# A change to a kernel

A Trainium2 kernel in Tile for eight cores. Each change is traced through the code before it is run; then its result is given, and at the end why.

## The inputs

From the reference program:

~~~python
D_MODEL = 1024
BATCH = 1
SEQ = 1024
DEPTH = 1
CHUNK = 64
Q_BLOCK = 128
HEAD_DIM = 64
MIX_WIDTH = D_MODEL
A_WIDTH = MIX_WIDTH // 2
B_WIDTH = MIX_WIDTH - A_WIDTH
A_HEADS = A_WIDTH // HEAD_DIM
B_HEADS = B_WIDTH // HEAD_DIM
KV_LATENT = 128
IDX_HEADS = 4
IDX_DIM = 32
TOPK_MAX = 256
NUM_BUCKETS = 32
MAX_DISTANCE = 128
ROPE_BASE = 10000.0
RMS_EPS = 1e-6
GN_EPS = 1e-5
FFN_HIDDEN = ((-(-(8 * D_MODEL) // 3) + 255) // 256) * 256
IN_SIZES = [A_WIDTH, KV_LATENT, IDX_HEADS * IDX_DIM, IDX_DIM, IDX_HEADS,
            B_WIDTH, B_WIDTH, B_WIDTH, B_WIDTH]
IN_WIDTH = sum(IN_SIZES)
IN_OFFSETS = [int(o) for o in np.cumsum(IN_SIZES)[:-1]]
kernel_name = "hybrid_dsa_retention_chunk_causal"
_drawn_inputs = setup_float32
def setup_float32(seed: int = 0) -> dict:
    key = jax.random.key(0)
    ks = jax.random.split(key, 20)
    f32 = jnp.float32
    def nrm(k, shape, fan_in):
        return jax.random.normal(k, shape, f32) * fan_in ** -0.5
    def gain(k, shape):
        return 1.0 + 0.02 * jax.random.normal(k, shape, f32)
    return {
        "x": jax.random.normal(ks[0], (BATCH, SEQ, D_MODEL), f32),
        "norm1_w": gain(ks[1], (DEPTH, D_MODEL)),
        "w_in": nrm(ks[2], (DEPTH, D_MODEL, IN_WIDTH), D_MODEL),
        "q_norm_w": gain(ks[3], (DEPTH, HEAD_DIM)),
        "k_norm_w": gain(ks[4], (DEPTH, HEAD_DIM)),
        "kv_norm_w": gain(ks[5], (DEPTH, KV_LATENT)),
        "w_uk": nrm(ks[6], (DEPTH, KV_LATENT, HEAD_DIM), KV_LATENT),
        "w_uv": nrm(ks[7], (DEPTH, KV_LATENT, HEAD_DIM), KV_LATENT),
        "rel_bias": 0.1 * jax.random.normal(ks[8], (NUM_BUCKETS, A_HEADS), f32),
        "ret_gn_w": gain(ks[9], (DEPTH, B_WIDTH)),
        "ret_gn_b": 0.02 * jax.random.normal(ks[10], (DEPTH, B_WIDTH), f32),
        "w_out": nrm(ks[11], (DEPTH, MIX_WIDTH, D_MODEL), MIX_WIDTH),
        "norm2_w": gain(ks[12], (DEPTH, D_MODEL)),
        "w_gate": nrm(ks[13], (DEPTH, D_MODEL, FFN_HIDDEN), D_MODEL),
        "w_up": nrm(ks[14], (DEPTH, D_MODEL, FFN_HIDDEN), D_MODEL),
        "w_down": nrm(ks[15], (DEPTH, FFN_HIDDEN, D_MODEL), FFN_HIDDEN),
    }
def setup_float32(seed=0):
    import zlib
    import numpy as np
    out = dict(_drawn_inputs(seed))
    spreads = {}
    factors = {'q_norm_w': 8.0,
     'k_norm_w': 8.0,
     'kv_norm_w': 8.0,
     'rel_bias': 8.0,
     'ret_gn_w': 31.586,
     'ret_gn_b': 29.857,
     'norm2_w': 13.065}
    for name, (base, spread) in spreads.items():
        noise = np.random.default_rng([zlib.crc32(name.encode()), seed]).standard_normal(out[name].shape)
        drawn = base * np.exp(spread * noise) if base else spread * noise
        out[name] = __import__('jax').numpy.asarray(drawn.astype(out[name].dtype))
    for name, factor in factors.items():
        out[name] = (out[name] * factor).astype(out[name].dtype)
    return out
def setup_inputs():
    return {k: jnp.asarray(v).astype(jnp.bfloat16) for k, v in setup_float32(0).items()}
~~~

## The kernel

This version passes the check below. Parts that the changes do not touch are left out, as marked.

~~~python
import numpy as np
import ml_dtypes
import concourse.bass as bass
import concourse.tile as tile
from concourse import mybir
A = mybir.AluOpType
F = mybir.ActivationFunctionType
AX = mybir.AxisListType
f32 = mybir.dt.float32
bf16 = mybir.dt.bfloat16
RG = [list(range(8))]
EPS = 1e-6
GN_EPS = 1e-5
NEG = -1.0e30
BAD = -1.0e9
RAMP = 0.9e-24
NPASS = 9
NF = 2816
def input_shard_spec():
    return {"x": (None, ("core_a", "core_b", "hbm"), None)}
def _tables():
    p = np.arange(128)
# ... lines 23 to 49 left out
    ident = np.eye(128)
    i = np.arange(128)
    D = np.zeros((128, 8, 128))
    for h in range(8):
        D[:, h] = np.where(i[None] >= p[:, None], np.exp((i[None] - p[:, None]).clip(0) * lg[h]), 0) / 8.0
    QD = np.zeros((128, 4, 128))
    for pr in range(4):
# ... lines 57 to 69 left out
def kernel(tc, ins, outs):
    nc = tc.nc
    V, S, G, T, SP = nc.vector, nc.scalar, nc.gpsimd, nc.tensor, nc.sync
# ... lines 73 to 77 left out
    tb_d = nc.dram_tensor("t_bias", [8, 768], bf16, kind="Internal")
    w_in = ins["w_in"][0].rearrange("(k p) n -> p k n", p=128)
    w_out = ins["w_out"][0].rearrange("(k p) n -> p k n", p=128)
    w_g = ins["w_gate"][0].rearrange("(k p) n -> p k n", p=128)
    w_u = ins["w_up"][0].rearrange("(k p) n -> p k n", p=128)
    w_d = ins["w_down"][0].rearrange("(k p) n -> p k n", p=128)
    def bvec(name, n):
        ap = ins[name]
        return bass.AP(ap.tensor if hasattr(ap, "tensor") else ap, 0, [[0, 128], [1, n]])
    def dep(a, b, sync=True):
        tc.add_manual_dep(
            a.ins, b.ins.name,
            mybir.DependencyInfo(
                mybir.DependencyClass.Sync if sync else mybir.DependencyClass.NoSync,
                mybir.DependencyReason.DATA), reason="order")
    with tc.sbuf_pool(name="wbig", bufs=1) as WP, tc.sbuf_pool(name="per", bufs=1) as P, \
            tc.sbuf_pool(name="wk", bufs=2) as K, tc.psum_pool(name="ps", bufs=1) as PS:
        def pa(name):
            return PS.tile([128, 1024], f32, name=name, tag="A", bufs=2)
        def pb(name, shape, dt=f32):
            return PS.tile(shape, dt, name=name, tag="B", bufs=2)
        def pr_(name, shape, dt=f32):
            return PS.tile(shape, dt, name=name, tag="R", bufs=2)
        NT = [(0, 512), (512, 1024), (1024, 1536), (1536, 2048), (2048, 2560), (2560, 2816)]
        U0 = 45632
        O0 = U0 + 45056
        WIN = WP.tile([128, 8, 2852], bf16, name="WIN", offset=0)
        WOUT = WP.tile([128, 8, 1024], bf16, name="WOUT", offset=O0)
        WU = [WP.tile([128, 8, b - a], bf16, name="WU%d" % i, offset=U0 + i * 8192) for i, (a, b) in enumerate(NT)]
        WG = [WP.tile([128, 8, b - a], bf16, name="WG%d" % i, offset=i * 8192) for i, (a, b) in enumerate(NT)]
        WD = [WP.tile([128, min(4, 22 - 4 * j), 1024], bf16, name="WD%d" % j, offset=(j // 2) * 8192 + (U0 if j % 2 else 0))
              for j in range(6)]
        LB = WP.tile([128, 8, 1024], bf16, name="LB", offset=24576)
        PC = [(0, 512), (512, 768), (768, 1024)]
        EVO = [WP.tile([128, 8, b - a], bf16, name="EVO%d" % i, offset=O0 + a * 16) for i, (a, b) in enumerate(PC)]
        pid_sp = SP.partition_id()
        pid_v = V.partition_id()
        def rsq(out, in0, add, tmp, n=1):
            V.tensor_scalar(out=tmp, in0=in0, scalar1=add, scalar2=None, op0=A.add)
            G.tensor_tensor(out=out, in0=tmp, in1=mh[:, 0:n], op=A.pow)
        last = [None]
        def ld(out, in_, gate=None):
            d = SP.dma_start(out=out, in_=in_)
            if last[0] is not None:
                dep(d, last[0], False)
            if gate is not None:
                dep(d, gate)
            last[0] = d
            return d
        def ldw(src, a, b, gate=None):
            return ld(WIN[:, :, a:b], src[:, :, a:b], gate)
        x = P.tile([128, 1024], bf16, name="x")
        ld(x[:], ins["x"][0])
        cb = P.tile([128, 1792], bf16, name="cb")
        cbi = P.tile([128, 128], bf16, name="cbi")
        S.dma_start(out=cbi[:], in_=cb_d[:, 0:128])
        vec = P.tile([17, 128], bf16, name="vec")
        S.dma_start(out=vec[0:8, :], in_=ins["norm1_w"][0].rearrange("(k p) -> k p", p=128))
        S.dma_start(out=vec[16:17, :], in_=ins["kv_norm_w"][0:1, :])
        mh = P.tile([128, 8], f32, name="mh")
        V.memset(mh[:], -0.5)
        act0 = P.tile([128, 1], f32, name="act0")
        S.activation(out=act0[:], in_=mh[:, 0:1], func=F.Exp)
        ldw(w_in, 512, 804)
        ld(vec[8:16, :], ins["norm2_w"][0].rearrange("(k p) -> k p", p=128))
        wkv = P.tile([128, 128], bf16, name="wkv")
        ld(wkv[:, 0:64], ins["w_uk"][0])
        ld(wkv[:, 64:128], ins["w_uv"][0])
        knw = P.tile([128, 64], bf16, name="knw")
        ld(knw[:], bvec("k_norm_w", 64))
        rb = P.tile([32, 8], bf16, name="rb")
        ld(rb[:], ins["rel_bias"][:, :])
        oh = K.tile([32, 768], bf16, name="oh", tag="zf2")
        ld(oh[:], oh_d[:, :])
        ldw(w_in, 0, 512)
        qnw = P.tile([128, 64], bf16, name="qnw")
        ld(qnw[:], bvec("q_norm_w", 64))
        per = P.tile([128, 144], f32, name="per")
        ld(per[:], per_d[bass.ds(pid_sp * 128, 128), :])
        base = K.tile([128, 1024], f32, name="base", tag="sc")
        ld(base[:], base_d[bass.ds(pid_sp * 128, 128), :])
        ident = cbi[:]
        flip = cb[:, 128:256]
        Dt = cb[:, 256:1280]
        QDt = cb[:, 1280:1792]
        EVIK = P.tile([96, 15, 128], bf16, name="EVIK", tag="evik")
        EVK = P.tile([128, 15, 194], bf16, name="EVK", tag="evk")
        EVU = P.tile([128, 8, 256], bf16, name="EVU", tag="evu")
        wz = K.tile([128, 512], bf16, name="wz", tag="pe")
        V.memset(wz[:], 0.0)
        ones = P.tile([128, 8], bf16, name="ones")
# ... lines 169 to 171 left out
        skv = P.tile([128, 194], bf16, name="skv")
        kaug = P.tile([128, 128], bf16, name="kaug")
        qaug = P.tile([128, 8, 128], bf16, name="qaug")
# ... lines 175 to 180 left out
        junk = K.tile([128, 1024], bf16, name="junk", tag="junk", bufs=1)
        st = P.tile([128, 64], f32, name="st")
        pvec = pr_("pvec", [128, 17], bf16)
        T.transpose(pvec[:], vec[:], ident[0:17, 0:17])
        nv = P.tile([128, 17], f32, name="nv")
        V.tensor_copy(out=nv[:], in_=pvec[:])
# ... lines 187 to 189 left out
        hi = [P.tile([128, 2, 128], bf16, name="hi%d" % k) for k in range(4)]
        lo = [P.tile([128, 2, 128], bf16, name="lo%d" % k) for k in range(4)]
        for k in range(4):
            xtf = K.tile([128, 2, 128], f32, name="xtf", tag="rt%d" % (1 + k % 2))
# ... lines 194 to 196 left out
            V.tensor_tensor(out=lo[k][:], in0=xtf[:], in1=hi[k][:], op=A.subtract)
        S.activation(out=junk[:], in_=x[:], func=F.Square, scale=1.0 / 32, accum_out=st[:, 0:1])
        rstd = st[:, 1:2]
        epsv = st[:, 2:3]
        rsq(rstd, st[:, 0:1], EPS, st[:, 12:13])
        V.tensor_scalar(out=epsv, in0=st[:, 0:1], scalar1=EPS, scalar2=EPS, op0=A.add, op1=A.mult)
        def xs(k, both=True):
            return ([hi[k // 2][:, k % 2, :], lo[k // 2][:, k % 2, :]] if both else [hi[k // 2][:, k % 2, :]])
        def zmm(ps, a, b, both):
            for k in range(8):
                l = xs(k, both)
                for i, src in enumerate(l):
                    m = T.matmul(ps, lhsT=src, rhs=WIN[:, k, a:b], start=(k == 0 and i == 0), stop=(k == 7 and i == len(l) - 1))
                    if k == 0 and i == 0:
                        first = m
            return first
# ... lines 213 to 219 left out
        cth = P.tile([128, 2, 128], bf16, name="cth")
        S.activation(out=cth[:, 0, :], in_=pct[:], func=F.Copy, scale=nv[:, 16:17])
        V.scalar_tensor_tensor(out=cth[:, 1, :], in0=pct[:], scalar=nv[:, 16:17], in1=cth[:, 0, :], op0=A.mult, op1=A.subtract)
        ikaug = P.tile([128, 96], bf16, name="ikaug")
        S.activation(out=ikaug[:, 0:64].rearrange("p (a b) -> p a b", a=2), in_=zi[:, 128:160].unsqueeze(1).to_broadcast([128, 2, 32]),
                     func=F.Copy, scale=rstd)
        V.scalar_tensor_tensor(out=ikaug[:, 64:96], in0=zi[:, 128:160], scalar=rstd, in1=ikaug[:, 0:32], op0=A.mult, op1=A.subtract)
        pik = pr_("pik", [96, 128], bf16)
        T.transpose(pik[:], ikaug[:], ident)
        sik = P.tile([96, 128], bf16, name="sik")
        V.tensor_copy(out=sik[:], in_=pik[:])
# ... lines 231 to 233 left out
        csq = P.tile([128, 128], bf16, name="csq")
        S.activation(out=csq[:], in_=pct[:], func=F.Square, scale=128.0 ** -0.5)
        T.matmul(pkv[:, 128:129], lhsT=csq[:], rhs=ones[:, 0:1], start=True, stop=True)
        V.tensor_scalar(out=st[:, 4:5], in0=pkv[:, 128:129], scalar1=epsv, scalar2=EPS, op0=A.add, op1=A.mult)
        rsq(st[:, 5:6], pkv[:, 128:129], epsv, st[:, 13:14])
        S.activation(out=junk[:, 128:192], in_=pkv[:, 0:64], func=F.Square, scale=0.125, accum_out=st[:, 6:7])
        rsq(st[:, 8:9], st[:, 6:7], st[:, 4:5], st[:, 14:15])
        V.scalar_tensor_tensor(out=kaug[:, 1:65], in0=pkv[:, 0:64], scalar=st[:, 8:9], in1=knw[:], op0=A.mult, op1=A.mult)
        V.scalar_tensor_tensor(out=kaug[:, 65:128], in0=pkv[:, 0:63], scalar=st[:, 8:9], in1=knw[:, 0:63], op0=A.mult, op1=A.mult)
        pkt = pr_("pkt", [128, 128], bf16)
        T.transpose(pkt[:], kaug[:], ident)
        V.tensor_copy(out=skv[:, 0:128], in_=pkt[:])
        S.activation(out=skv[:, 128:192], in_=pkv[:, 64:128], func=F.Copy, scale=st[:, 5:6])
        ziq = P.tile([128, 164], f32, name="ziq")
        S.copy(out=ziq[:], in_=zi[:])
        iqaug = P.tile([128, 4, 96], bf16, name="iqaug")
        iqv = ziq[:, 0:128].rearrange("p (h d) -> p h d", h=4)
        S.copy(out=iqaug[:, :, 0:32], in_=iqv)
        S.copy(out=iqaug[:, :, 64:96], in_=iqv)
        V.tensor_tensor(out=iqaug[:, :, 32:64], in0=iqv, in1=iqaug[:, :, 0:32], op=A.subtract)
# ... lines 254 to 256 left out
        iqT = P.tile([96, 4, 128], bf16, name="iqT", tag="iqT")
        S.copy(out=iqT[:], in_=piq[:])
        iw = ziq[:, 160:164]
        iwp = P.tile([128, 8], f32, name="iwp")
        V.tensor_scalar(out=iwp[:, 0:4], in0=iw, scalar1=0.0, scalar2=None, op0=A.max)
        V.tensor_scalar(out=iwp[:, 4:8], in0=iw, scalar1=0.0, scalar2=None, op0=A.min)
        sT_ = K.tile([8, 768], bf16, name="sT_", tag="zf2")
# ... lines 264 to 278 left out
        BQ = P.tile([128, 8, 256], bf16, name="BQ")
        BK = P.tile([128, 2, 8, 128], bf16, name="BK")
        tbt = tb_d[:, :].tensor
        ld(BQ[:], bass.AP(tbt, 0, [[1, 128], [768, 8], [1, 256]]))
        for s in range(2):
            ld(BK[:, s, :, :], bass.AP(tbt, 384 + 128 - 128 * s, [[1, 128], [768, 8], [1, 128]]))
        ldw(w_in, 804, 1316, trig1)
        ldw(w_in, 2340, 2852, trig1)
        def zcol(a, ps, both=False):
            return zmm(ps, a, a + 512, both)
        zqp = pa("zqp")
        zq = zqp[:, 0:512]
        zcol(0, zq, True)
        sq = K.tile([128, 512], f32, name="sq", tag="zf")
        S.activation(out=sq[:], in_=zq, func=F.Square, scale=0.125)
        qs = P.tile([128, 24], f32, name="qs")
        V.tensor_reduce(out=qs[:, 0:8], in_=sq[:].rearrange("p (h d) -> p h d", h=8), axis=AX.X, op=A.add)
        rsq(qs[:, 16:24], qs[:, 0:8], epsv, qs[:, 8:16], 8)
        qw8 = P.tile([128, 64], f32, name="qw8")
        V.tensor_scalar(out=qw8[:], in0=qnw[:], scalar1=0.125, scalar2=None, op0=A.mult)
        q1 = K.tile([128, 8, 64], f32, name="q1", tag="zf")
        V.tensor_tensor(out=q1[:], in0=zq.rearrange("p (h d) -> p h d", h=8),
                        in1=qs[:, 16:24].unsqueeze(2).to_broadcast([128, 8, 64]), op=A.mult)
        q2 = K.tile([128, 8, 64], f32, name="q2", tag="zf")
        G.tensor_tensor(out=q2[:], in0=q1[:], in1=qw8[:].unsqueeze(1).to_broadcast([128, 8, 64]), op=A.mult)
        S.copy(out=qaug[:, :, 1:65], in_=q2[:])
        G.tensor_tensor(out=qaug[:, :, 65:128], in0=q2[:, :, 0:63], in1=qaug[:, :, 1:64], op=A.subtract)
        qT = [P.tile([128, 2, 128], bf16, name="qT%d" % i, tag="qT%d" % i) for i in range(4)]
        pqt = pb("pqt", [128, 8, 128], bf16)
        for h in range(8):
            T.transpose(pqt[:, h, :], qaug[:, h, :], ident)
        for i in range(4):
            S.copy(out=qT[i][:], in_=pqt[:, 2 * i:2 * i + 2, :])
        ikw = P.tile([96, 8, 128], bf16, name="ikw", tag="ikw")
        V.tensor_copy(out=ikw[:], in_=EVIK[:, bass.ds(pid_v, 8), :])
        ikwf = ikw[:].rearrange("p a b -> p (a b)")
        kw = P.tile([128, 8, 128], bf16, name="kw")
        vw = P.tile([128, 8, 66], bf16, name="vw", tag="vw")
        kwf = kw[:].rearrange("p a b -> p (a b)")
        ss = P.tile([128, 64], f32, name="ss")
        sc = base
        for h in range(4):
# ... lines 321 to 323 left out
            rl = K.tile([128, 1024], f32, name="rl", tag="f4")
# ... lines 325 to 330 left out
            s2t = K.tile([128, 1024], f32, name="s2t", tag="sc")
            V.scalar_tensor_tensor(out=s2t[:], in0=rl[:], scalar=iw[:, h:h + 1], in1=sc[:], op0=A.mult, op1=A.add)
            sc = s2t
        ng, gk, wid, mid = (ss[:, 14 + i:15 + i] for i in range(4))
        invw, nmid, nmid1 = (ss[:, 18 + i:19 + i] for i in range(3))
        u = K.tile([128, 1024], f32, name="u", tag="f4")
        V.tensor_scalar(out=u[:], in0=sc[:], scalar1=gk, scalar2=ng, op0=A.mult, op1=A.max)
        V.reciprocal(out=invw, in_=wid)
        V.scalar_tensor_tensor(out=nmid, in0=mid, scalar=-1.0, in1=invw, op0=A.mult, op1=A.mult)
        V.tensor_scalar(out=nmid1, in0=nmid, scalar1=1.0, scalar2=None, op0=A.add)
        sp = K.tile([128, 1024], f32, name="sp", tag="sc")
        V.scalar_tensor_tensor(out=sp[:], in0=u[:], scalar=0.0, in1=sc[:], op0=A.min, op1=A.add)
        s16 = P.tile([128, 1024], bf16, name="s16", tag="s16")
        V.tensor_scalar(out=s16[:], in0=sp[:], scalar1=invw, scalar2=nmid, op0=A.mult, op1=A.add)
        nsp = K.tile([128, 1024], f32, name="nsp", tag="f4")
        S.activation(out=nsp[:], in_=sp[:], func=F.Identity, scale=invw, bias=nmid1)
        mjunk = P.tile([128, 1024], bf16, name="mjunk", tag="mjunk")
        tt = P.tile([128, 2 * NPASS + 2], f32, name="tt")
        ab = P.tile([128, 2 * NPASS + 2], f32, name="ab")
        pm2 = P.tile([128, 2 * NPASS], f32, name="pm2")
# ... lines 351 to 366 left out
        ms = K.tile([128, 1024], f32, name="ms", tag="sc")
        V.scalar_tensor_tensor(out=ms[:], in0=s16[:], scalar=hi_t, in1=nsp[:], op0=A.is_lt, op1=A.mult)
        pen = ss[:, 24:24 + NPASS]
        V.tensor_scalar(out=pen, in0=cc_, scalar1=0.0, scalar2=-2000.0, op0=A.is_ge, op1=A.mult)
        V.tensor_tensor_reduce(out=ss[:, 36:36 + NPASS], in0=cc_, in1=pen, scale=1.0, scalar=-6.5, op0=A.add, op1=A.max, accum_out=ss[:, 22:23])
        mx8 = P.tile([128, 8], f32, name="mx8")
        V.max(out=mx8[:], in_=ms[:])
        oj = P.tile([128, 8], f32, name="oj")
        V.scalar_tensor_tensor(out=oj[:], in0=per[:, 124:132], scalar=ss[:, 22:23], in1=mx8[:], op0=A.is_equal, op1=A.mult, accum_out=ss[:, 23:24])
        mneg = P.tile([128, 1024], bf16, name="mneg")
        V.tensor_scalar(out=mneg[:], in0=nsp[:], scalar1=ss[:, 23:24], scalar2=NEG, op0=A.is_le, op1=A.mult)
        cos = P.tile([128, 64], f32, name="cos")
        V.tensor_scalar(out=cos[:], in0=per[:, 0:64], scalar1=rstd, scalar2=None, op0=A.mult)
        def rot(zsrc, dst, e):
            zz = zsrc.rearrange("p (h t d) -> p h t d", h=8, t=2)
            dd = dst.rearrange("p (h t d) -> p h t d", h=8, t=2)
            cb_ = cos[:, 0:32].unsqueeze(1).to_broadcast([128, 8, 32])
            sb_ = cos[:, 32:64].unsqueeze(1).to_broadcast([128, 8, 32])
            t1 = K.tile([128, 8, 32], f32, name="t1", tag="rt1")
            t2 = K.tile([128, 8, 32], f32, name="t2", tag="rt2")
            e.tensor_tensor(out=t1[:], in0=zz[:, :, 0, :], in1=cb_, op=A.mult)
            e.tensor_tensor(out=t2[:], in0=zz[:, :, 1, :], in1=sb_, op=A.mult)
            e.tensor_tensor(out=dd[:, :, 0, :], in0=t1[:], in1=t2[:], op=A.subtract)
            t3 = K.tile([128, 8, 32], f32, name="t3", tag="rt1")
            t4 = K.tile([128, 8, 32], f32, name="t4", tag="rt2")
            e.tensor_tensor(out=t3[:], in0=zz[:, :, 0, :], in1=sb_, op=A.mult)
            e.tensor_tensor(out=t4[:], in0=zz[:, :, 1, :], in1=cb_, op=A.mult)
            e.tensor_tensor(out=dd[:, :, 1, :], in0=t3[:], in1=t4[:], op=A.add)
        zkv = pa("zkv")
        dep(zcol(1316, zkv[:, 0:512]), pdl, False)
        zkf = K.tile([128, 512], f32, name="zkf", tag="zk")
        S.copy(out=zkf[:], in_=zkv[:, 0:512])
        zcol(1828, zkv[:, 512:1024])
        vr = P.tile([128, 512], bf16, name="vr", tag="vr")
        S.activation(out=vr[:], in_=zkv[:, 512:1024], func=F.Copy, scale=rstd)
        kr = K.tile([128, 512], f32, name="kr", tag="zk")
        rot(zkf[:], kr[:], G)
        kdec = P.tile([128, 512], bf16, name="kdec", tag="kdec")
        G.tensor_tensor(out=kdec[:].rearrange("p (h d) -> p h d", h=8), in0=kr[:].rearrange("p (h d) -> p h d", h=8),
                        in1=per[:, 100:108].unsqueeze(2).to_broadcast([128, 8, 64]), op=A.mult)
        krb = P.tile([128, 512], bf16, name="krb", tag="krb")
        G.tensor_copy(out=krb[:], in_=kr[:])
        pu = pr_("pu", [128, 4, 128])
        for pr in range(4):
            T.matmul(pu[:, pr, :], lhsT=kdec[:, pr * 128:(pr + 1) * 128], rhs=vr[:, pr * 128:(pr + 1) * 128], start=True, stop=True)
        su = P.tile([128, 4, 64], bf16, name="su")
        S.copy(out=su[0:64], in_=pu[0:64, :, 0:64])
        S.copy(out=su[64:128], in_=pu[64:128, :, 64:128])
# ... lines 415 to 418 left out
        gnw = P.tile([128, 512], bf16, name="gnw", tag="gnw")
        ld(gnw[:], bvec("ret_gn_w", 512), trig1)
        gnb = P.tile([128, 512], bf16, name="gnb", tag="gnb")
        ld(gnb[:], bvec("ret_gn_b", 512), trig1)
        ld(WOUT[:], w_out, trig2)
        for i, (a, b) in enumerate(NT):
            ld(WU[i][:], w_u[:, :, a:b], trig2)
        for i in (0, 1, 2, 5):
            a, b = NT[i]
            ld(WG[i][:], w_g[:, :, a:b])
        V.tensor_copy(out=kw[:], in_=EVK[:, bass.ds(pid_v, 8), 0:128])
        V.tensor_copy(out=vw[:], in_=EVK[:, bass.ds(pid_v, 8), 128:194])
        for h in range(8):
            pl = pa("pl")
            for c in range(2):
                T.matmul(pl[:, c * 512:(c + 1) * 512], lhsT=qT[h // 2][:, h % 2, :], rhs=kwf[:, c * 512:(c + 1) * 512], start=True, stop=(c == 0))
            T.matmul(pl[:, 768:1024], lhsT=flip, rhs=BQ[:, h, :], start=False, stop=True)
            S.copy(out=LB[:, h, :], in_=pl[:])
        ob = P.tile([128, 512], bf16, name="ob", tag="ob")
        zqb = pr_("zqb", [128, 512])
        zcol(804, zqb[:])
        zqbf = K.tile([128, 512], f32, name="zqbf", tag="zk")
        S.copy(out=zqbf[:], in_=zqb[:])
        qrb = P.tile([128, 512], bf16, name="qrb", tag="kdec")
# ... lines 443 to 445 left out
        rh = P.tile([128, 1], f32, name="rh")
        V.tensor_scalar(out=rh[:], in0=rstd, scalar1=0.5, scalar2=None, op0=A.mult)
        th = K.tile([128, 512], f32, name="th", tag="zf2")
        S.activation(out=th[:], in_=zg[:], func=F.Tanh, scale=rh[:])
        zgh = K.tile([128, 512], f32, name="zgh", tag="zf2")
        S.activation(out=zgh[:], in_=zg[:], func=F.Copy, scale=rh[:])
        swu = P.tile([128, 7, 4, 64], bf16, name="swu", tag="evik")
        G.tensor_tensor(out=swu[:], in0=EVU[:, 0:7, :].rearrange("p r (a e) -> p r a e", a=4),
                        in1=per[:, 68:96].rearrange("p (r a) -> p r a", r=7).unsqueeze(3).to_broadcast([128, 7, 4, 64]), op=A.mult)
        ptk = pr_("ptk", [128, 8, 128], bf16)
        for pr in range(4):
            T.transpose(ptk[:, pr, :], krb[:, pr * 128:(pr + 1) * 128], ident)
            T.transpose(ptk[:, 4 + pr, :], qrb[:, pr * 128:(pr + 1) * 128], ident)
        kqT = P.tile([128, 8, 128], bf16, name="kqT", tag="ikw")
        S.copy(out=kqT[:], in_=ptk[:])
        qdT = P.tile([128, 4, 128], bf16, name="qdT", tag="qdT")
        G.tensor_tensor(out=qdT[:], in0=kqT[:, 4:8, :], in1=QDt.rearrange("p (a b) -> p a b", a=4), op=A.mult)
        pst = pr_("pst", [128, 256])
        for r in range(7):
            T.matmul(pst[:], lhsT=ident, rhs=swu[:, r, :, :].rearrange("p a e -> p (a e)"), start=(r == 0), stop=(r == 6))
        stt = P.tile([128, 4, 64], bf16, name="stt")
        S.copy(out=stt[:].rearrange("p a e -> p (a e)"), in_=pst[:])
        ST = P.tile([128, 16, 128], bf16, name="ST", tag="evu")
        sTf, sTr = ST[:, 0:8, :], ST[:, 8:16, :]
        for i in range(2):
            prs = pr_("prs%d" % i, [128, 4, 128])
            for pr in range(4):
                sl = slice(64 * i, 64 * i + 64)
                T.matmul(prs[:, pr, :], lhsT=kqT[sl, pr, :], rhs=kqT[sl, 4 + pr, :], start=True, stop=True)
            S.copy(out=sTf.rearrange("p (a b) c -> p a b c", b=2)[:, :, i, :], in_=prs[:])
        G.tensor_tensor(out=sTr, in0=sTf, in1=Dt.rearrange("p (a c) -> p a c", c=128), op=A.mult)
        ys = P.tile([128, 8, 64], f32, name="ys", tag="evk")
        for i in range(2):
            pys = pr_("py%d" % i, [128, 4, 64])
            sl = slice(64 * i, 64 * i + 64)
            for pr in range(4):
                h = 2 * pr + i
                T.matmul(pys[:, pr, :], lhsT=sTr[:, h, :], rhs=vr[:, h * 64:(h + 1) * 64], start=True, stop=False)
                T.matmul(pys[:, pr, :], lhsT=qdT[sl, pr, :], rhs=stt[sl, pr, :], start=False, stop=True)
            S.copy(out=ys[:].rearrange("p (a b) e -> p a b e", b=2)[:, :, i, :], in_=pys[:])
        oa = P.tile([128, 512], bf16, name="oa")
        nmx = P.tile([128, 8], bf16, name="nmx")
        po = None
        for h in range(8):
            lj = K.tile([128, 1024], bf16, name="lj", tag="junk", bufs=1)
            lttr = V.tensor_tensor_reduce(out=lj[:], in0=LB[:, h, :], in1=mneg[:], scale=1.0, scalar=-3.0e38, op0=A.add, op1=A.max, accum_out=st[:, 48 + h:49 + h])
            if h % 2 == 0:
                continue
            V.tensor_scalar(out=nmx[:, h - 1:h + 1], in0=st[:, 47 + h:49 + h], scalar1=-1.0, scalar2=None, op0=A.mult)
            pm = pb("pm", [1, 2, 128])
            for i in range(2):
                T.matmul(pm[:, i, :], lhsT=nmx[:, h - 1 + i:h + i], rhs=ident, start=True, stop=True)
            S.copy(out=qT[h // 2][0:1, :, :], in_=pm[:])
        for h in range(8):
            pp = pa("pp")
            for s in range(8):
                ps = pp[:, s * 128:(s + 1) * 128]
                T.matmul(ps, lhsT=mneg[:, s * 128:(s + 1) * 128], rhs=ident, start=True, stop=False)
                if s >= 6:
                    T.matmul(ps, lhsT=flip, rhs=BK[:, s - 6, h, :], start=False, stop=False)
                T.matmul(ps, lhsT=kw[:, s, :], rhs=qT[h // 2][:, h % 2, :], start=False, stop=True)
            pe = K.tile([128, 8, 128], bf16, name="pe", tag="pe")
# ... lines 508 to 510 left out
            for s in range(8):
                T.matmul(po[:, h % 4, :], lhsT=pe[:, s, :], rhs=vw[:, s, 0:65], start=(s == 0), stop=(s == 7))
            if h % 4 == 3:
                rc = K.tile([128, 4], f32, name="rc", tag="rc")
# ... lines 515 to 517 left out
        gs = P.tile([128, 40], f32, name="gs")
        sg = K.tile([128, 512], f32, name="sg", tag="zk")
        G.tensor_tensor(out=sg[:], in0=th[:], in1=zgh[:], op=A.mult)
        sg2 = K.tile([128, 512], f32, name="sg2", tag="zk")
# ... lines 522 to 525 left out
        yc = K.tile([128, 8, 64], f32, name="yc", tag="zf")
        G.tensor_tensor(out=yc[:], in0=ys[:], in1=gs[:, 8:16].unsqueeze(2).to_broadcast([128, 8, 64]), op=A.subtract)
        ysq = K.tile([128, 8, 64], f32, name="ysq", tag="zf")
# ... lines 529 to 531 left out
        sgw = K.tile([128, 512], f32, name="sgw", tag="zf2")
        G.tensor_tensor(out=sgw[:], in0=sg2[:], in1=gnw[:], op=A.mult)
        sgb = K.tile([128, 512], f32, name="sgb", tag="zf2")
        G.tensor_tensor(out=sgb[:], in0=sg2[:], in1=gnb[:], op=A.mult)
        y2 = K.tile([128, 8, 64], f32, name="y2", tag="zf")
# ... lines 537 to 540 left out
        for i in (3, 4):
            a, b = NT[i]
            ld(WG[i][:], w_g[:, :, a:b])
        oT = [P.tile([128, 4, 128], bf16, name="oT%d" % c, tag="oT%d" % c) for c in range(2)]
# ... lines 545 to 557 left out
        x2 = K.tile([128, 1024], f32, name="x2", tag="sc")
        x2b = P.tile([128, 1024], bf16, name="x2b", tag="s16")
        hT = [P.tile([128, 4, 128], bf16, name="hT%d" % c, tag=("gnb", "vw")[c]) for c in range(2)]
        for c in range(2):
# ... lines 562 to 566 left out
            V.tensor_tensor(out=hT[c][:], in0=px2[:], in1=nv[:, 8 + 4 * c:12 + 4 * c].unsqueeze(2).to_broadcast([128, 4, 128]), op=A.mult)
        junk2 = K.tile([128, 1024], bf16, name="junk2", tag="junk", bufs=1)
# ... lines 569 to 571 left out
        for c in range(2):
            sl = slice(c * 512, (c + 1) * 512)
            V.tensor_tensor(out=x2[:, sl], in0=px[c][:, 0:512], in1=x[:, sl], op=A.add)
        aT = [P.tile([128, 4, 128], bf16, name="aT%d" % i, tag=("krb", "kdec", "vr", "qdT", "iqT", "gnw")[i]) for i in range(6)]
        for i, (a, b) in enumerate(NT):
            n = b - a
            pg = pb("pg", [128, 512])
            pup = pr_("pup", [128, 512])
            for k in range(8):
                T.matmul(pg[:, 0:n], lhsT=hT[k // 4][:, k % 4, :], rhs=WG[i][:, k, :], start=(k == 0), stop=(k == 7))
            for k in range(8):
                T.matmul(pup[:, 0:n], lhsT=hT[k // 4][:, k % 4, :], rhs=WU[i][:, k, :], start=(k == 0), stop=(k == 7))
            sl_ = K.tile([128, 512], f32, name="sl_", tag="zf")
            S.activation(out=sl_[:, 0:n], in_=pg[:, 0:n], func=F.Silu, scale=rstd2)
            ac = K.tile([128, 512], bf16, name="ac", tag="pe")
            V.scalar_tensor_tensor(out=ac[:, 0:n], in0=pup[:, 0:n], scalar=rstd2, in1=sl_[:, 0:n], op0=A.mult, op1=A.mult)
            pat = PS.tile([128, 4, 128], bf16, name="pat", tag="A", bufs=2)
            for j in range(n // 128):
                T.transpose(pat[:, j, :], ac[:, j * 128:(j + 1) * 128], ident)
            S.copy(out=aT[i][:, 0:n // 128, :], in_=pat[:, 0:n // 128, :])
# ... lines 592 to 595 left out
        fin = [P.tile([128, b - a], bf16, name="fin%d" % i, tag=("ob", "qT0", "qT1")[i]) for i, (a, b) in enumerate(PC)]
        pf = pa("pf")
        for i, (a, b) in enumerate(PC):
            for k in range(22):
                T.matmul(pf[:, a:b], lhsT=aT[k // 4][:, k % 4, :], rhs=WD[k // 4][:, k % 4, a:b], start=(k == 0), stop=(k == 21))
            V.tensor_tensor(out=fin[i][:], in0=pf[:, a:b], in1=x2[:, a:b], op=A.add)
# ... lines 602 to 609 left out
~~~

## The check

Each version is built for the chip and then run in the instruction-level simulator with its race detector on. The run must end, and the outputs must be finite and agree with the reference within bounds. A version can fail by a data race, a semaphore race, a deadlock, NaN or inf, wrong values, a read of memory that it has not written, or a refusal by the build. The simulator fills memory that was never written with NaN and refuses most reads of bytes that still belong to an earlier tile. Tile gives a tile its slot at its first write; tiles of one tag take their slots in the order in which the code first writes them, while other ready work may be reordered; a deadlock over slots is found when the kernel is built.

## Change 1, to the kernel above

~~~diff
--- before.py
+++ after.py
@@ -107,7 +107,7 @@
         WG = [WP.tile([128, 8, b - a], bf16, name="WG%d" % i, offset=i * 8192) for i, (a, b) in enumerate(NT)]
         WD = [WP.tile([128, min(4, 22 - 4 * j), 1024], bf16, name="WD%d" % j, offset=(j // 2) * 8192 + (U0 if j % 2 else 0))
               for j in range(6)]
-        LB = WP.tile([128, 8, 1024], bf16, name="LB", offset=24576)
+        LB = WP.tile([128, 8, 1024], bf16, name="LB", offset=U0 + 24576)
         PC = [(0, 512), (512, 768), (768, 1024)]
         EVO = [WP.tile([128, 8, b - a], bf16, name="EVO%d" % i, offset=O0 + a * 16) for i, (a, b) in enumerate(PC)]
         pid_sp = SP.partition_id()
@@ -132,14 +132,14 @@
         cbi = P.tile([128, 128], bf16, name="cbi")
         S.dma_start(out=cbi[:], in_=cb_d[:, 0:128])
         vec = P.tile([17, 128], bf16, name="vec")
-        S.dma_start(out=vec[0:8, :], in_=ins["norm1_w"][0].rearrange("(k p) -> k p", p=128))
+        ld(vec[0:8, :], ins["norm1_w"][0].rearrange("(k p) -> k p", p=128))
+        S.dma_start(out=vec[8:16, :], in_=ins["norm2_w"][0].rearrange("(k p) -> k p", p=128))
         S.dma_start(out=vec[16:17, :], in_=ins["kv_norm_w"][0:1, :])
         mh = P.tile([128, 8], f32, name="mh")
         V.memset(mh[:], -0.5)
         act0 = P.tile([128, 1], f32, name="act0")
         S.activation(out=act0[:], in_=mh[:, 0:1], func=F.Exp)
         ldw(w_in, 512, 804)
-        ld(vec[8:16, :], ins["norm2_w"][0].rearrange("(k p) -> k p", p=128))
         wkv = P.tile([128, 128], bf16, name="wkv")
         ld(wkv[:, 0:64], ins["w_uk"][0])
         ld(wkv[:, 64:128], ins["w_uv"][0])
@@ -165,7 +165,7 @@
         EVU = P.tile([128, 8, 256], bf16, name="EVU", tag="evu")
         wz = K.tile([128, 512], bf16, name="wz", tag="pe")
         V.memset(wz[:], 0.0)
-        ones = P.tile([128, 8], bf16, name="ones")
+        ones = P.tile([128, 128], bf16, name="ones")
         V.memset(ones[:], 1.0)
         G.memset(EVIK[:, 0:7, :], 0.0)
         G.memset(EVK[:, 0:7, :], 0.0)
@@ -194,7 +194,7 @@
             V.tensor_tensor(out=xtf[:], in0=pxt[k // 2][:, 2 * (k % 2):2 * (k % 2) + 2, :],
                             in1=nv[:, 2 * k:2 * k + 2].unsqueeze(2).to_broadcast([128, 2, 128]), op=A.mult)
             S.copy(out=hi[k][:], in_=xtf[:])
-            V.tensor_tensor(out=lo[k][:], in0=xtf[:], in1=hi[k][:], op=A.subtract)
+            (G if k % 2 else V).tensor_tensor(out=lo[k][:], in0=xtf[:], in1=hi[k][:], op=A.subtract)
         S.activation(out=junk[:], in_=x[:], func=F.Square, scale=1.0 / 32, accum_out=st[:, 0:1])
         rstd = st[:, 1:2]
         epsv = st[:, 2:3]
@@ -277,11 +277,7 @@
         ldw(w_in, 1828, 2340, trig1)
         ld(cb[:], cb_d[:, :], trig1)
         BQ = P.tile([128, 8, 256], bf16, name="BQ")
-        BK = P.tile([128, 2, 8, 128], bf16, name="BK")
-        tbt = tb_d[:, :].tensor
-        ld(BQ[:], bass.AP(tbt, 0, [[1, 128], [768, 8], [1, 256]]))
-        for s in range(2):
-            ld(BK[:, s, :, :], bass.AP(tbt, 384 + 128 - 128 * s, [[1, 128], [768, 8], [1, 128]]))
+        ld(BQ[:], bass.AP(tb_d[:, :].tensor, 0, [[1, 128], [768, 8], [1, 256]]))
         ldw(w_in, 804, 1316, trig1)
         ldw(w_in, 2340, 2852, trig1)
         def zcol(a, ps, both=False):
@@ -289,26 +285,12 @@
         zqp = pa("zqp")
         zq = zqp[:, 0:512]
         zcol(0, zq, True)
-        sq = K.tile([128, 512], f32, name="sq", tag="zf")
-        S.activation(out=sq[:], in_=zq, func=F.Square, scale=0.125)
+        zqf = K.tile([128, 512], f32, name="zqf", tag="zf")
+        S.copy(out=zqf[:], in_=zq)
+        sq = K.tile([128, 512], f32, name="sq", tag="zf2")
+        S.activation(out=sq[:], in_=zqf[:], func=F.Square, scale=0.125)
         qs = P.tile([128, 24], f32, name="qs")
         V.tensor_reduce(out=qs[:, 0:8], in_=sq[:].rearrange("p (h d) -> p h d", h=8), axis=AX.X, op=A.add)
-        rsq(qs[:, 16:24], qs[:, 0:8], epsv, qs[:, 8:16], 8)
-        qw8 = P.tile([128, 64], f32, name="qw8")
-        V.tensor_scalar(out=qw8[:], in0=qnw[:], scalar1=0.125, scalar2=None, op0=A.mult)
-        q1 = K.tile([128, 8, 64], f32, name="q1", tag="zf")
-        V.tensor_tensor(out=q1[:], in0=zq.rearrange("p (h d) -> p h d", h=8),
-                        in1=qs[:, 16:24].unsqueeze(2).to_broadcast([128, 8, 64]), op=A.mult)
-        q2 = K.tile([128, 8, 64], f32, name="q2", tag="zf")
-        G.tensor_tensor(out=q2[:], in0=q1[:], in1=qw8[:].unsqueeze(1).to_broadcast([128, 8, 64]), op=A.mult)
-        S.copy(out=qaug[:, :, 1:65], in_=q2[:])
-        G.tensor_tensor(out=qaug[:, :, 65:128], in0=q2[:, :, 0:63], in1=qaug[:, :, 1:64], op=A.subtract)
-        qT = [P.tile([128, 2, 128], bf16, name="qT%d" % i, tag="qT%d" % i) for i in range(4)]
-        pqt = pb("pqt", [128, 8, 128], bf16)
-        for h in range(8):
-            T.transpose(pqt[:, h, :], qaug[:, h, :], ident)
-        for i in range(4):
-            S.copy(out=qT[i][:], in_=pqt[:, 2 * i:2 * i + 2, :])
         ikw = P.tile([96, 8, 128], bf16, name="ikw", tag="ikw")
         V.tensor_copy(out=ikw[:], in_=EVIK[:, bass.ds(pid_v, 8), :])
         ikwf = ikw[:].rearrange("p a b -> p (a b)")
@@ -331,6 +313,24 @@
             s2t = K.tile([128, 1024], f32, name="s2t", tag="sc")
             V.scalar_tensor_tensor(out=s2t[:], in0=rl[:], scalar=iw[:, h:h + 1], in1=sc[:], op0=A.mult, op1=A.add)
             sc = s2t
+        rsq(qs[:, 16:24], qs[:, 0:8], epsv, qs[:, 8:16], 8)
+        qw8 = P.tile([128, 64], f32, name="qw8")
+        V.tensor_scalar(out=qw8[:], in0=qnw[:], scalar1=0.125, scalar2=None, op0=A.mult)
+        q1 = K.tile([128, 8, 64], f32, name="q1", tag="zf")
+        G.tensor_tensor(out=q1[:], in0=zqf[:].rearrange("p (h d) -> p h d", h=8),
+                        in1=qs[:, 16:24].unsqueeze(2).to_broadcast([128, 8, 64]), op=A.mult)
+        q2 = K.tile([128, 8, 64], f32, name="q2", tag="zf")
+        G.tensor_tensor(out=q2[:], in0=q1[:], in1=qw8[:].unsqueeze(1).to_broadcast([128, 8, 64]), op=A.mult)
+        S.copy(out=qaug[:, :, 1:65], in_=q2[:])
+        G.tensor_tensor(out=qaug[:, :, 65:128], in0=q2[:, :, 0:63], in1=qaug[:, :, 1:64], op=A.subtract)
+        qT = [P.tile([128, 128], bf16, name="qT%d" % i, tag="qT%d" % i) for i in range(8)]
+        pqt = pb("pqt", [128, 8, 128], bf16)
+        for h in range(8):
+            tq = T.transpose(pqt[:, h, :], qaug[:, h, :], ident)
+            if h == 0:
+                dep(tq, pdl, False)
+        for i in range(8):
+            S.copy(out=qT[i][:], in_=pqt[:, i, :])
         ng, gk, wid, mid = (ss[:, 14 + i:15 + i] for i in range(4))
         invw, nmid, nmid1 = (ss[:, 18 + i:19 + i] for i in range(3))
         u = K.tile([128, 1024], f32, name="u", tag="f4")
@@ -375,6 +375,14 @@
         V.scalar_tensor_tensor(out=oj[:], in0=per[:, 124:132], scalar=ss[:, 22:23], in1=mx8[:], op0=A.is_equal, op1=A.mult, accum_out=ss[:, 23:24])
         mneg = P.tile([128, 1024], bf16, name="mneg")
         V.tensor_scalar(out=mneg[:], in0=nsp[:], scalar1=ss[:, 23:24], scalar2=NEG, op0=A.is_le, op1=A.mult)
+        V.tensor_copy(out=kw[:], in_=EVK[:, bass.ds(pid_v, 8), 0:128])
+        V.tensor_copy(out=vw[:], in_=EVK[:, bass.ds(pid_v, 8), 128:194])
+        for h in range(8):
+            pl = pa("pl")
+            for c in range(2):
+                T.matmul(pl[:, c * 512:(c + 1) * 512], lhsT=qT[h][:], rhs=kwf[:, c * 512:(c + 1) * 512], start=True, stop=(c == 0))
+            T.matmul(pl[:, 768:1024], lhsT=flip, rhs=BQ[:, h, :], start=False, stop=True)
+            S.copy(out=LB[:, h, :], in_=pl[:])
         cos = P.tile([128, 64], f32, name="cos")
         V.tensor_scalar(out=cos[:], in0=per[:, 0:64], scalar1=rstd, scalar2=None, op0=A.mult)
         def rot(zsrc, dst, e):
@@ -420,20 +428,10 @@
         ld(gnw[:], bvec("ret_gn_w", 512), trig1)
         gnb = P.tile([128, 512], bf16, name="gnb", tag="gnb")
         ld(gnb[:], bvec("ret_gn_b", 512), trig1)
-        ld(WOUT[:], w_out, trig2)
-        for i, (a, b) in enumerate(NT):
-            ld(WU[i][:], w_u[:, :, a:b], trig2)
-        for i in (0, 1, 2, 5):
+        ld(WOUT[:], w_out)
+        for t, i in (("u", 0), ("g", 0), ("u", 1), ("g", 1), ("u", 2), ("g", 2), ("g", 3), ("g", 4), ("g", 5), ("u", 5)):
             a, b = NT[i]
-            ld(WG[i][:], w_g[:, :, a:b])
-        V.tensor_copy(out=kw[:], in_=EVK[:, bass.ds(pid_v, 8), 0:128])
-        V.tensor_copy(out=vw[:], in_=EVK[:, bass.ds(pid_v, 8), 128:194])
-        for h in range(8):
-            pl = pa("pl")
-            for c in range(2):
-                T.matmul(pl[:, c * 512:(c + 1) * 512], lhsT=qT[h // 2][:, h % 2, :], rhs=kwf[:, c * 512:(c + 1) * 512], start=True, stop=(c == 0))
-            T.matmul(pl[:, 768:1024], lhsT=flip, rhs=BQ[:, h, :], start=False, stop=True)
-            S.copy(out=LB[:, h, :], in_=pl[:])
+            ld((WU if t == "u" else WG)[i][:], (w_u if t == "u" else w_g)[:, :, a:b], trig2)
         ob = P.tile([128, 512], bf16, name="ob", tag="ob")
         zqb = pr_("zqb", [128, 512])
         zcol(804, zqb[:])
@@ -452,64 +450,74 @@
         swu = P.tile([128, 7, 4, 64], bf16, name="swu", tag="evik")
         G.tensor_tensor(out=swu[:], in0=EVU[:, 0:7, :].rearrange("p r (a e) -> p r a e", a=4),
                         in1=per[:, 68:96].rearrange("p (r a) -> p r a", r=7).unsqueeze(3).to_broadcast([128, 7, 4, 64]), op=A.mult)
-        ptk = pr_("ptk", [128, 8, 128], bf16)
-        for pr in range(4):
-            T.transpose(ptk[:, pr, :], krb[:, pr * 128:(pr + 1) * 128], ident)
-            T.transpose(ptk[:, 4 + pr, :], qrb[:, pr * 128:(pr + 1) * 128], ident)
-        kqT = P.tile([128, 8, 128], bf16, name="kqT", tag="ikw")
-        S.copy(out=kqT[:], in_=ptk[:])
-        qdT = P.tile([128, 4, 128], bf16, name="qdT", tag="qdT")
-        G.tensor_tensor(out=qdT[:], in0=kqT[:, 4:8, :], in1=QDt.rearrange("p (a b) -> p a b", a=4), op=A.mult)
-        pst = pr_("pst", [128, 256])
-        for r in range(7):
-            T.matmul(pst[:], lhsT=ident, rhs=swu[:, r, :, :].rearrange("p a e -> p (a e)"), start=(r == 0), stop=(r == 6))
-        stt = P.tile([128, 4, 64], bf16, name="stt")
-        S.copy(out=stt[:].rearrange("p a e -> p (a e)"), in_=pst[:])
-        ST = P.tile([128, 16, 128], bf16, name="ST", tag="evu")
-        sTf, sTr = ST[:, 0:8, :], ST[:, 8:16, :]
-        for i in range(2):
-            prs = pr_("prs%d" % i, [128, 4, 128])
-            for pr in range(4):
-                sl = slice(64 * i, 64 * i + 64)
-                T.matmul(prs[:, pr, :], lhsT=kqT[sl, pr, :], rhs=kqT[sl, 4 + pr, :], start=True, stop=True)
-            S.copy(out=sTf.rearrange("p (a b) c -> p a b c", b=2)[:, :, i, :], in_=prs[:])
-        G.tensor_tensor(out=sTr, in0=sTf, in1=Dt.rearrange("p (a c) -> p a c", c=128), op=A.mult)
-        ys = P.tile([128, 8, 64], f32, name="ys", tag="evk")
-        for i in range(2):
-            pys = pr_("py%d" % i, [128, 4, 64])
-            sl = slice(64 * i, 64 * i + 64)
-            for pr in range(4):
-                h = 2 * pr + i
-                T.matmul(pys[:, pr, :], lhsT=sTr[:, h, :], rhs=vr[:, h * 64:(h + 1) * 64], start=True, stop=False)
-                T.matmul(pys[:, pr, :], lhsT=qdT[sl, pr, :], rhs=stt[sl, pr, :], start=False, stop=True)
-            S.copy(out=ys[:].rearrange("p (a b) e -> p a b e", b=2)[:, :, i, :], in_=pys[:])
         oa = P.tile([128, 512], bf16, name="oa")
         nmx = P.tile([128, 8], bf16, name="nmx")
         po = None
         for h in range(8):
             lj = K.tile([128, 1024], bf16, name="lj", tag="junk", bufs=1)
             lttr = V.tensor_tensor_reduce(out=lj[:], in0=LB[:, h, :], in1=mneg[:], scale=1.0, scalar=-3.0e38, op0=A.add, op1=A.max, accum_out=st[:, 48 + h:49 + h])
-            if h % 2 == 0:
+            if h in (2, 4, 6):
                 continue
-            V.tensor_scalar(out=nmx[:, h - 1:h + 1], in0=st[:, 47 + h:49 + h], scalar1=-1.0, scalar2=None, op0=A.mult)
+            h0 = h if h < 2 else h - 1
+            n = h + 1 - h0
+            V.tensor_scalar(out=nmx[:, h0:h + 1], in0=st[:, 48 + h0:49 + h], scalar1=-1.0, scalar2=None, op0=A.mult)
             pm = pb("pm", [1, 2, 128])
-            for i in range(2):
-                T.matmul(pm[:, i, :], lhsT=nmx[:, h - 1 + i:h + i], rhs=ident, start=True, stop=True)
-            S.copy(out=qT[h // 2][0:1, :, :], in_=pm[:])
+            for i in range(n):
+                T.matmul(pm[:, i, :], lhsT=nmx[:, h0 + i:h0 + i + 1], rhs=ident, start=True, stop=True)
+            for i in range(n):
+                S.copy(out=qT[h0 + i][0:1, :], in_=pm[:, i, :])
         for h in range(8):
             pp = pa("pp")
             for s in range(8):
                 ps = pp[:, s * 128:(s + 1) * 128]
                 T.matmul(ps, lhsT=mneg[:, s * 128:(s + 1) * 128], rhs=ident, start=True, stop=False)
                 if s >= 6:
-                    T.matmul(ps, lhsT=flip, rhs=BK[:, s - 6, h, :], start=False, stop=False)
-                T.matmul(ps, lhsT=kw[:, s, :], rhs=qT[h // 2][:, h % 2, :], start=False, stop=True)
+                    T.matmul(ps, lhsT=BQ[:, h, (s - 6) * 128:(s - 5) * 128], rhs=flip, start=False, stop=False)
+                T.matmul(ps, lhsT=kw[:, s, :], rhs=qT[h][:], start=False, stop=True)
             pe = K.tile([128, 8, 128], bf16, name="pe", tag="pe")
             S.activation(out=pe[:].rearrange("p a b -> p (a b)"), in_=pp[:], func=F.Exp)
             if h % 4 == 0:
                 po = pb("po", [128, 4, 65])
             for s in range(8):
-                T.matmul(po[:, h % 4, :], lhsT=pe[:, s, :], rhs=vw[:, s, 0:65], start=(s == 0), stop=(s == 7))
+                pvl = T.matmul(po[:, h % 4, :], lhsT=pe[:, s, :], rhs=vw[:, s, 0:65], start=(s == 0), stop=(s == 7))
+            if h == 1:
+                ptk = pr_("ptk", [128, 8, 128], bf16)
+                for pr in range(4):
+                    m = T.transpose(ptk[:, pr, :], krb[:, pr * 128:(pr + 1) * 128], ident)
+                    dep(m, pvl, False)
+                    T.transpose(ptk[:, 4 + pr, :], qrb[:, pr * 128:(pr + 1) * 128], ident)
+                kqT = P.tile([128, 8, 128], bf16, name="kqT", tag="ikw")
+                S.copy(out=kqT[:], in_=ptk[:])
+                qdT = P.tile([128, 4, 128], bf16, name="qdT", tag="qdT")
+                G.tensor_tensor(out=qdT[:], in0=kqT[:, 4:8, :], in1=QDt.rearrange("p (a b) -> p a b", a=4), op=A.mult)
+            if h == 2:
+                pst = pr_("pst", [128, 256])
+                for r in range(7):
+                    m = T.matmul(pst[:], lhsT=ident, rhs=swu[:, r, :, :].rearrange("p a e -> p (a e)"), start=(r == 0), stop=(r == 6))
+                    dep(m, pvl, False)
+                stt = P.tile([128, 4, 64], bf16, name="stt")
+                S.copy(out=stt[:].rearrange("p a e -> p (a e)"), in_=pst[:])
+                ST = P.tile([128, 16, 128], bf16, name="ST", tag="evu")
+                sTf, sTr = ST[:, 0:8, :], ST[:, 8:16, :]
+                for i in range(2):
+                    prs = pr_("prs%d" % i, [128, 4, 128])
+                    for pr in range(4):
+                        sl = slice(64 * i, 64 * i + 64)
+                        m = T.matmul(prs[:, pr, :], lhsT=kqT[sl, pr, :], rhs=kqT[sl, 4 + pr, :], start=True, stop=True)
+                        dep(m, pvl, False)
+                    S.copy(out=sTf.rearrange("p (a b) c -> p a b c", b=2)[:, :, i, :], in_=prs[:])
+                G.tensor_tensor(out=sTr, in0=sTf, in1=Dt.rearrange("p (a c) -> p a c", c=128), op=A.mult)
+            if h == 4:
+                ys = P.tile([128, 8, 64], f32, name="ys", tag="evk")
+                for i in range(2):
+                    pys = pr_("py%d" % i, [128, 4, 64])
+                    sl = slice(64 * i, 64 * i + 64)
+                    for pr in range(4):
+                        h = 2 * pr + i
+                        m = T.matmul(pys[:, pr, :], lhsT=sTr[:, h, :], rhs=vr[:, h * 64:(h + 1) * 64], start=True, stop=False)
+                        dep(m, pvl, False)
+                        T.matmul(pys[:, pr, :], lhsT=qdT[sl, pr, :], rhs=stt[sl, pr, :], start=False, stop=True)
+                    S.copy(out=ys[:].rearrange("p (a b) e -> p a b e", b=2)[:, :, i, :], in_=pys[:])
             if h % 4 == 3:
                 rc = K.tile([128, 4], f32, name="rc", tag="rc")
                 V.reciprocal(out=rc[:], in_=po[:, :, 64])
@@ -540,7 +548,7 @@
         G.tensor_tensor(out=ob[:], in0=y2f, in1=sgb[:], op=A.add)
         for i in (3, 4):
             a, b = NT[i]
-            ld(WG[i][:], w_g[:, :, a:b])
+            ld(WU[i][:], w_u[:, :, a:b])
         oT = [P.tile([128, 4, 128], bf16, name="oT%d" % c, tag="oT%d" % c) for c in range(2)]
         pot = pr_("pot", [128, 4, 128], bf16)
         for k in range(4):
@@ -564,41 +572,52 @@
             px2 = pr_("px2", [128, 4, 128], bf16)
             for k in range(4):
                 T.transpose(px2[:, k, :], x2b[:, (4 * c + k) * 128:(4 * c + k + 1) * 128], ident)
-            V.tensor_tensor(out=hT[c][:], in0=px2[:], in1=nv[:, 8 + 4 * c:12 + 4 * c].unsqueeze(2).to_broadcast([128, 4, 128]), op=A.mult)
+            hTl = V.tensor_tensor(out=hT[c][:], in0=px2[:], in1=nv[:, 8 + 4 * c:12 + 4 * c].unsqueeze(2).to_broadcast([128, 4, 128]), op=A.mult)
         junk2 = K.tile([128, 1024], bf16, name="junk2", tag="junk", bufs=1)
         S.activation(out=junk2[:], in_=x2b[:], func=F.Square, scale=1.0 / 32, accum_out=st[:, 9:10])
         rstd2 = st[:, 11:12]
         rsq(rstd2, st[:, 9:10], EPS, st[:, 15:16])
         for c in range(2):
             sl = slice(c * 512, (c + 1) * 512)
-            V.tensor_tensor(out=x2[:, sl], in0=px[c][:, 0:512], in1=x[:, sl], op=A.add)
+            m = V.tensor_tensor(out=x2[:, sl], in0=px[c][:, 0:512], in1=x[:, sl], op=A.add)
+            dep(m, hTl, False)
         aT = [P.tile([128, 4, 128], bf16, name="aT%d" % i, tag=("krb", "kdec", "vr", "qdT", "iqT", "gnw")[i]) for i in range(6)]
         for i, (a, b) in enumerate(NT):
             n = b - a
-            pg = pb("pg", [128, 512])
-            pup = pr_("pup", [128, 512])
-            for k in range(8):
-                T.matmul(pg[:, 0:n], lhsT=hT[k // 4][:, k % 4, :], rhs=WG[i][:, k, :], start=(k == 0), stop=(k == 7))
-            for k in range(8):
-                T.matmul(pup[:, 0:n], lhsT=hT[k // 4][:, k % 4, :], rhs=WU[i][:, k, :], start=(k == 0), stop=(k == 7))
-            sl_ = K.tile([128, 512], f32, name="sl_", tag="zf")
-            S.activation(out=sl_[:, 0:n], in_=pg[:, 0:n], func=F.Silu, scale=rstd2)
-            ac = K.tile([128, 512], bf16, name="ac", tag="pe")
-            V.scalar_tensor_tensor(out=ac[:, 0:n], in0=pup[:, 0:n], scalar=rstd2, in1=sl_[:, 0:n], op0=A.mult, op1=A.mult)
-            pat = PS.tile([128, 4, 128], bf16, name="pat", tag="A", bufs=2)
-            for j in range(n // 128):
-                T.transpose(pat[:, j, :], ac[:, j * 128:(j + 1) * 128], ident)
-            S.copy(out=aT[i][:, 0:n // 128, :], in_=pat[:, 0:n // 128, :])
+            nb = n // 128
+            pg = pb("pg", [128, 4, 128])
+            pup = pr_("pup", [128, 4, 128])
+            for ps, w in ((pg, WG), (pup, WU)):
+                for j in range(nb):
+                    for k in range(8):
+                        T.matmul(ps[:, j, :], lhsT=w[i][:, k, j * 128:(j + 1) * 128], rhs=hT[k // 4][:, k % 4, :], start=(k == 0), stop=(k == 7))
+            if i == 0:
+                dg = K.tile([128, 2, 128], bf16, name="dg", tag="rt1")
+                V.tensor_scalar(out=dg[:, 0, :], in0=ident, scalar1=rstd2, scalar2=None, op0=A.mult)
+                V.scalar_tensor_tensor(out=dg[:, 1, :], in0=ident, scalar=rstd2, in1=dg[:, 0, :], op0=A.mult, op1=A.subtract)
+                pR = PS.tile([128, 128], f32, name="pR", tag="A", bufs=2)
+                for j in range(2):
+                    T.matmul(pR[:], lhsT=ones[:], rhs=dg[:, j, :], start=(j == 0), stop=(j == 1))
+                R = P.tile([128, 128], f32, name="R")
+                V.tensor_copy(out=R[:], in_=pR[:])
+            Rb = R[:].unsqueeze(1).to_broadcast([128, nb, 128])
+            g1 = K.tile([128, 4, 128], f32, name="g1", tag="zf")
+            V.tensor_tensor(out=g1[:, 0:nb, :], in0=pg[:, 0:nb, :], in1=Rb, op=A.mult)
+            sl_ = K.tile([128, 4, 128], f32, name="sl_", tag="zf2")
+            S.activation(out=sl_[:, 0:nb, :], in_=g1[:, 0:nb, :], func=F.Silu)
+            slr = K.tile([128, 4, 128], f32, name="slr", tag="zk")
+            G.tensor_tensor(out=slr[:, 0:nb, :], in0=sl_[:, 0:nb, :], in1=Rb, op=A.mult)
+            V.tensor_tensor(out=aT[i][:, 0:nb, :], in0=pup[:, 0:nb, :], in1=slr[:, 0:nb, :], op=A.mult)
         for j in range(6):
             a = 4 * j
             b = min(22, a + 4)
             ld(WD[j][:], w_d[:, a:b, :])
-        fin = [P.tile([128, b - a], bf16, name="fin%d" % i, tag=("ob", "qT0", "qT1")[i]) for i, (a, b) in enumerate(PC)]
-        pf = pa("pf")
+        fin = [P.tile([128, b - a], bf16, name="fin%d" % i, tag=("ob", "fin1", "fin2")[i]) for i, (a, b) in enumerate(PC)]
+        pf = [PS.tile([128, b - a], f32, name="pf%d" % i, tag=("A", "A", "B")[i], bufs=2) for i, (a, b) in enumerate(PC)]
         for i, (a, b) in enumerate(PC):
             for k in range(22):
-                T.matmul(pf[:, a:b], lhsT=aT[k // 4][:, k % 4, :], rhs=WD[k // 4][:, k % 4, a:b], start=(k == 0), stop=(k == 21))
-            V.tensor_tensor(out=fin[i][:], in0=pf[:, a:b], in1=x2[:, a:b], op=A.add)
+                T.matmul(pf[i][:], lhsT=aT[k // 4][:, k % 4, :], rhs=WD[k // 4][:, k % 4, a:b], start=(k == 0), stop=(k == 21))
+            V.tensor_tensor(out=fin[i][:], in0=pf[i][:], in1=x2[:, a:b], op=A.add)
         ov = outs[0][0].rearrange("(r p) f -> p r f", p=128)
         with tc.collective(replica_groups=RG, shared_outs=[e[:] for e in EVO], sems=len(PC)) as cc:
             for i, (a, b) in enumerate(PC):
~~~

### Trace

1. Hunks in order.
 - `LB` moves to byte U0+24576 of the WP space.
 - The `norm1_w` and `norm2_w` loads swap queues.
 - `ones` grows to 128 columns, and `lo[k]` for odd k goes to `G`.
 - `BK` goes, and one `ld` of `BQ` remains.
 - The q path copies `zq` to `zqf` (tag zf), puts `sq` in zf2, and moves below the score loop; `qT` becomes eight [128,128] tiles.
 - The `kw`/`vw` copies and the `pl` loop move up, ahead of `cos`.
 - The weight loads are reordered; `WU[3]` and `WU[4]` now come late.
 - The retention work (`ptk`, `pst`, `prs`, `pys`, tag R) moves inside the attention loop `for h in range(8)` at h==1, 2 and 4.
 - The max loop handles heads 0 and 1 singly.
 - The `pp` bias uses `BQ` as lhsT and `flip` as rhs.
 - The FFN makes transposed products with `R`, `dg`, `pR`; `fin` and `pf` get new tags and tiles.

2. Placement of `LB`. U0 = 45632, so LB spans 70208 to 86592 (8·1024·2 = 16384 bytes). `WU3` spans 70208–78400 and `WU4` 78400–86592; `WU5` begins at 86592 and `O0` at 90688. Is a weight load issued over live LB rows? The early list holds u0, u1, u2, u5 and g0 to g5, with no u3 or u4. `ld(WU[i][:], ...)` for i in (3, 4) stands after the attention loop, hence after every `lttr` read of LB. WIN ends at 45632, so LB no longer overlaps it. Closed.

3. Weight order on SP. WG0 at offset 0 lies over WIN, whose readers `zcol(804, ...)` and the zg product are traced later. Do those readers need anything behind WG0 on SP? Their columns come from `ldw(w_in, 804, 1316, trig1)` and `ldw(w_in, 2340, 2852, trig1)`, which precede WG0 in the chain. No circular wait is visible.

4. `vec`. Rows 0–8 come by SP, rows 8–16 and 16–17 by S. All 17 rows have a writer before `T.transpose(pvec[:], vec[:], ...)`. `ones` is filled whole by `V.memset(ones[:], 1.0)`. The `G` subtraction of `xtf` and `hi` reads SBUF tiles only, and `q1` on `G` reads `zqf`, SBUF too, so the ban on GpSimd in PSUM is respected.

5. Tags zf and zf2. zf order is zqf, q1, q2: q2 takes zqf's slot after `sq` and `q1` have read it. zf2 order is oh, sT_, sq: sq waits for oh, which was consumed early. `pdl` is named in the moved block; its definition is in a left-out range, and the printed `zkv` line uses it later than this, so its definition point cannot be judged exactly from what is printed.

6. Max loop. h=0: h0=0, n=1, `nmx[:, 0:1]` from `st[:, 48:49]`. h=1: h0=1, n=1, `st[:, 49:50]`. h=2 continues. h=3: h0=2, n=2, `st[:, 50:52]`. h=7: h0=6, n=2, `st[:, 54:56]`. Widths match, and only `pm[:, 0:n]` is read. Closed.

7. Bias orientation. `BQ[p,h,c]` holds table entry p+c. In `pl`, flip as lhsT gives entry 127−q+c at (q, c) if flip is the reversal its use suggests (part of `_tables` is left out). In `pp`, `lhsT=BQ[:, h, (s-6)*128:(s-5)*128], rhs=flip` gives at (a, b) the entry 127−b+a+128(s−6): the transpose of the same thing. Shapes are [128,128] by [128,128].

8. The attention loop, run by hand. h=0: `if h % 4 == 0` makes the first `po`; the eight matmuls write `po[:, 0, :]`; no retention block; `h % 4 == 3` is false. h=1: writes `po[:, 1, :]`, then `ptk`, `kqT`, `qdT`; the inner names are `pr` and `m`. h=2: `pst` loops over r, `prs` over i and pr; h is untouched. h=3: `po[:, 3, :]` is written and `V.reciprocal(out=rc[:], in_=po[:, :, 64])` reads four columns, all written.

9. h=4. A second `po` is made by `pb("po", [128, 4, 65])`, and the eight matmuls write only `po[:, 0, :]`. Then `if h == 4:` enters the ys block, with this line inside its `pr` loop: `h = 2 * pr + i`. Does this reach the enclosing loop's variable? There is no function boundary, so it does. i=0: h = 0, 2, 4, 6. i=1: h = 1, 3, 5, 7. The block leaves h = 7.

10. The next statement of the same trip is `if h % 4 == 3:`. With h = 7 it is true, where the real trip number would have given 0. So `V.reciprocal(out=rc[:], in_=po[:, :, 64])` is traced on trip 4, with columns `po[:, 1, 64]`, `po[:, 2, 64]` and `po[:, 3, 64]` of the new tile never written. In the previous code the same assignment stood outside any `h` loop, where it was harmless.

11. Could scheduling put the later matmuls first? The writes to `po[:, 1..3, :]` are traced on trips 5, 6 and 7, after this read; the dependency is write-after-read, so those matmuls wait for the read. No order fills the columns beforehand.

12. What bytes are there? `po` is in tag B with two slots; first writes run pqt, four pm, po, po. The second po's slot was last held by a `pm` of [1, 2, 128], which writes partition 0 only, and before that by other tiles. Offsets 129·4, 194·4 and 259·4 bytes of each partition therefore hold an earlier tile's data or nothing. A `start=True` matmul, as the Trainium skill says for the first matmul of a group, clears written-bits over the bank but not data, and sets them only for the columns it writes; columns 129, 194 and 259 are not among them. The simulator refuses such a read, on every schedule.

13. Aftermath. Python's `for` rebinds h to 5 next, so trips 5 to 7 run normally and trip 7 repeats the normalisation with all four columns written. What the left-out lines 515–517 write on the false trip would probably be overwritten, so final values could even come right; that does not help a refused read.

14. Remaining places. FFN: each `ps[:, j, :]` group closes (k==7) before the next j opens in the bank, so bit clearing does no harm. `dg` is two [128,128] bf16 tables, `pR[m, n]` sums to rstd2 of token n, and `R` is written before `Rb` is used. `slr` on `G` reads `sl_` and `R`, both SBUF; each `V` product has one PSUM input. The last trip has nb=2, and `aT[5]` is read only for k=20, 21. `pf` becomes three tiles, each inside a bank, with a single accumulation group each. Removing BK's 4096 bytes outweighs R, fin1, fin2 and the wider ones.

15. Weighing. Steps 9–12 give a certain early read of three unwritten columns of the second `po`, from the rebinding of `h` inside the `h == 4` block. Nothing found is met before it. NaN on the way is the neighbouring description, if never-written bytes are read instead of refused. The forecast is a failure by a read of memory not written for that tile.

Verdict before the run: it reads memory that it has not written, or goes out of bounds (chance of passing: 4 in 100).

### Result

The version read memory that it had not written, or went out of bounds.

~~~text
concourse.bass_interp.WorkerFailure: Worker process crashed during simulation: 3 (exit code 1), 4 (exit code 1), 7 (exit code 1)
Worker 3 raised RuntimeError: Attempt to read data for psum tensor po_864 (id: 46) accessed memory that's potentially conflicting with
- pxt1_194 (line 98, id: 4)
- piq_299 (line 98, id: 10)
- pm_681 (line 98, id: 35)
[len(s
~~~

## Trying a fix

Step 9 already found this fault: `h = 2 * pr + i` rebinds the trip variable, so trip 4 runs the `V.reciprocal` of `po[:, :, 64]`. The message fits: `po_864` is the second `po`, and `pxt1_194`, `piq_299` and `pm_681` are earlier tiles whose bytes the unwritten columns still hold. The text is cut after `[len(s`. A repair needs another name for the inner head.

~~~diff
--- before.py
+++ after.py
@@ -514,6 +514,6 @@
                     sl = slice(64 * i, 64 * i + 64)
                     for pr in range(4):
-                        h = 2 * pr + i
-                        m = T.matmul(pys[:, pr, :], lhsT=sTr[:, h, :], rhs=vr[:, h * 64:(h + 1) * 64], start=True, stop=False)
+                        hr = 2 * pr + i
+                        m = T.matmul(pys[:, pr, :], lhsT=sTr[:, hr, :], rhs=vr[:, hr * 64:(hr + 1) * 64], start=True, stop=False)
                         dep(m, pvl, False)
                         T.matmul(pys[:, pr, :], lhsT=qdT[sl, pr, :], rhs=stt[sl, pr, :], start=False, stop=True)
~~~

With the inner head named `hr`, trip 4 keeps `h` at 4, the reciprocal is traced only on trips 3 and 7, and all four columns of each `po` are written by then. The `pys` operands keep their values and no tile grows. The open risk is a fault that the crash hid: the order of the late weight loads, the transposed FFN with `R`, or the three `pf` tiles. None was found in the printed lines, so passing is likely. Chance of passing: 85 in 100.

The patched version passed the check.

The run confirms that keeping `h` at 4 on that trip is enough for the check, with the rest of the change as it was; the patched version was not run on a chip. The patch cures the fault: the early reciprocal is no longer emitted. It adds no order and gives up no overlap and no part of the change. No hunk was tested alone, so none is proven by itself.

## Why change 1 failed

The deciding rule, that most reads of bytes which still belong to an earlier tile are refused, is the simulator's and is stated with the check. Before the change the retention block stood outside every loop over heads, so its assignment reached no later test.

On a chip the reciprocal would take stale PSUM. Whether trip 7 overwrites every effect depends on left-out lines, so harm there is unclear.

The trace in hindsight. Steps 9 and 10 decided it, by running the inner loop to h = 7 and carrying that into the `h % 4 == 3` test.

Step 12 is false in "pqt, four pm, po, po": the max loop skips h = 2, 4 and 6, so h = 0, 1, 3, 5 and 7 make five `pm` tiles. The second `po` still follows a `pm` in its slot, likely the one of h = 7, so the conclusion stands.

Step 13 rested on left-out lines, and step 5 left `pdl` open. The patched version passes with the `pdl` dependencies, the new load order and the FFN unchanged, which settles the doubt over `pdl` for the checker only; it never runs the false trip, so step 13's question stays open. The trace named no second fault.

To carry over. When a block of code is moved into a Python loop, check whether it assigns the loop's own variable or another name that the loop's later code reads, and carry the block's last value into each later use of that name, tests and indices alike, until it is assigned again.
